# Two-layer attention and short-convolution trunk with top-k key selection

A Trainium2 kernel in raw Bass, and a series of changes to it. Each change is traced through the code, then its result is given.

The kernel keeps the activations in SBUF and runs a loop over two layers on all engines at once. For each weight tile SP loads `ST[s]`, ACT copies its high part to `WH[s]`, Pool subtracts to get `WL[s]`, PE multiplies into `PS[s]`, and ACT or DVE empties `PS[s]` and raises `evac_done[s]`. In the prompt attention loop ACT copies one chunk of `Q` into `QST`, PE forms logits in `PB`, DVE takes the maximum, ACT the exponential, DVE the normalisation, and PE the transposes and value products, while gate products are woven in between. Many tensors are views laid over shared arenas such as `r_u` and `r_sg`. Semaphores with counts computed from layer, head and step order the handovers, and DVE orders most of its own dependent steps through `own.link`.

## The inputs

The reference program's inputs, by name, type and shape:

~~~text
x_prompt: float32 [1, 512, 1024]
x_sample: float32 [8, 4, 1024]
cache_k: float32 [2, 160, 128, 2, 128]
cache_v: float32 [2, 160, 128, 2, 128]
cache_idx_k: float32 [2, 160, 128, 64]
state_conv: float32 [2, 8, 2, 1024]
page_table: int32 [8, 16]
meta_tokens: float32 [16, 1024]
w_in: float32 [2, 1024, 7240]
conv_w: float32 [2, 3, 1024]
w_attn_out: float32 [2, 1024, 1024]
w_conv_out: float32 [2, 1024, 1024]
w_o: float32 [2, 1024, 1024]
ln1_g: float32 [2, 1024]
ln1_b: float32 [2, 1024]
w_up: float32 [2, 1024, 4096]
w_down: float32 [2, 4096, 1024]
ln2_g: float32 [2, 1024]
ln2_b: float32 [2, 1024]
~~~

## The kernel

This version passes the check below. Parts that the changes do not touch are left out, as marked.

~~~python
from contextlib import ExitStack, contextmanager
import concourse.bass as bass
from concourse import mybir
F32 = mybir.dt.float32
F32R = mybir.dt.float32r
BF16 = mybir.dt.bfloat16
I32 = mybir.dt.int32
U32 = mybir.dt.uint32
ACT = mybir.ActivationFunctionType
ALU = mybir.AluOpType
AX_X = mybir.AxisListType.X
P = 128
DM = 1024
KC = DM // P
DEPTH = 2
SEQ, N_META = 512, 16
RP = SEQ + N_META
NB, NS = 8, 4
RS = NB * NS
R = RP + RS
RH = R // 2
HEADS, KVH, HD = 8, 2, 128
GRP = HEADS // KVH
IH, ID = 8, 64
ROT, IDX_ROT = HD // 4, ID // 4
LAYER_LINKS, HEAD_LINKS = 384, 23
KV_W = KVH * HD
PAST, PAGE = 2048, 128
NPG = PAST // PAGE
TPP = PAST // P
KEYS_S = PAST + RS
TOPK_P, TOPK_S = SEQ // 4, 256
CW = 3
DFF = 4096
NG = DFF // DM
P_TOTAL = 7240
COL_Q, COL_K, COL_V, COL_QI, COL_KI = 0, 1024, 1280, 1536, 2048
COL_H, COL_BG, COL_CG, COL_GA, COL_GB = 2120, 3144, 4168, 5192, 6216
UE_W = 2 + RP + NB * (2 + NS)
ALPHA = float((2 * DEPTH) ** 0.25)
EPS = 1e-5
SC_HD = float(HD) ** -0.5
SC_WI = float(IH) ** -0.5 * float(ID) ** -0.5
NEG_KEY = -3.0e38
NEG_TAKEN = -3.3e38
NEG_CUT = -3.2e38
NEG_MASK = -1.0e30
TILES = [(0, 128), (128, 128), (256, 128), (384, 128), (512, 16), (528, 32)]
PTILES = TILES[:5]
KW = [min(c + 128, RP) for c, _ in PTILES]
USES = (73, 72)
QH, GA, GATES, CONV, AO, WO, MLP = -1, 0, 1, 5, 6, 7, 8
ORDER = (4, 0, 1, 2, 3)
def phase_use(s, ph):
    return (9, 8)[s] + 4 * ph
def gate_use(k, c):
    return k % 2, c * 2 + (phase_use(k % 2, GATES) + k // 2)
def keys(r):
    return (KW[r] + P - 1) // P
def apart(eng, started):
    eng.sem_inc(started, 1)
class Chain:
    def __init__(self, eng, sem, started):
        self.eng, self.sem, self.started, self.base, self.k = eng, sem, started, 0, 0
    def link(self, ins, alone=False):
        ins.then_inc(self.sem, 1)
        self.k += 1
        self.eng.wait_ge(self.sem, self.base + self.k)
        if alone:
            apart(self.eng, self.started)
    @contextmanager
    def fori(self, n, per):
        apart(self.eng, self.started)
        with self.eng.Fori(0, n) as i:
            base, k = self.base, self.k
            self.base, self.k = base + k + i * per, 0
            yield i
            assert self.k == per, (self.k, per)
        self.base, self.k = base, k + n * per
def trunk_program(nc, a):
    with ExitStack() as ctx:
        def sb(name, shape, dt):
            return ctx.enter_context(nc.sbuf_tensor(name, shape, dt))
        def arena(name, nbytes):
            off = (nc.sbuf_base + 31) // 32 * 32
            sb(name, [P, nbytes // 4], F32)
            return off
        def at(name, shape, dt, off):
            return nc.alloc_sbuf_tensor_at(name, shape, dt, offset=off)
        BIG = KC * R * 4
        X = sb("X", [P, KC, R], F32)
# ... lines 92 to 94 left out
        KVB = [[at(f"KVB{h}{b4}", [P, TPP // 2, KV_W], F32, (off_axh, off_axl, off_ahh, off_ahl)[2 * h + b4 // 2]
                   + b4 % 2 * (TPP // 2 * KV_W * 4)) for b4 in range(4)] for h in range(2)]
        IKB = [at(f"IKB{g}", [P, 4, TPP, ID], F32, o) for g, o in enumerate((off_ahh, off_ahl))]
        RELU_S = [at(f"RELU_S{g}", [P, KEYS_S], F32, o) for g, o in enumerate((off_ahh, off_ahl))]
        off_q = arena("r_q", BIG)
        Q = at("Q", [P, KC, R], F32, off_q)
        SD = at("SD", [P, R], F32, off_q)
        RSTD = at("RSTD", [P, R], F32, off_q + 4 * R)
        off_sg = arena("r_sg", BIG)
        SG = at("SG", [P, KC, R], F32, off_sg)
        QI = at("QI", [P, 4, R], F32, off_sg)
        KIT = [at(f"KIT{i}", [P, 512], F32, off_sg + 4 * 4 * R + i * 2048) for i in range(4)]
        SQ = at("SQ", [P, KC, R], F32, off_sg)
        off_bb = arena("r_bb", BIG)
        BB = at("BB", [P, KC, R], F32, off_bb)
        TK, o = [None], off_bb
        for r in range(1, 5):
            TK.append(at(f"TK{r}", [P, KW[r]], F32, o))
            o += 4 * KW[r]
        KNS = [at(f"KNS{i}", [P, KV_W], F32, o + 1024 * i) for i in range(2)]
        RELU_P = [at(f"RELU_P{i}", [P, RP], F32, o + 2048 + 2112 * i) for i in range(2)]
        ROPE = at("ROPE", [P, R], F32, o + 2048 + 4224)
        off_u = arena("r_u", 14528)
        UE = at("UE", [P, UE_W], F32, off_u)
        CY = at("CY", [P, R], F32, off_u + 2336)
        ICOS, ISIN = at("ICOS", [P, R], F32, off_u), at("ISIN", [P, R], F32, off_u + 2240)
        QCOS, QSIN = at("QCOS", [32, R], F32, off_u + 4480), at("QSIN", [32, R], F32, off_u + 6720)
        KI, KD = at("KI", [P, R], F32, off_u + 8960), at("KD", [P, R], F32, off_u + 11200)
        QS = at("QS", [P, NB, IH, NS], F32, off_u + 13440)
        QST = at("QST", [P, RP], F32, off_u + 4576)
        PP = [at(f"PP{i}", [P, RP], F32, off_u + 6688 + 2112 * i) for i in range(2)]
        PPT = [at(f"PPT{i}", [P, w], F32, off_u + 10912 + 2048 * i) for i, w in enumerate((512, 384))]
        MS = at("MS", [RS, KEYS_S], BF16, off_u)
        QP = at("QP", [P, NB, KVH, HEADS, NS], F32, off_u + 4160)
        KTR = [at(f"KTR{i}", [P, 512], F32, off_u + 6208 + 2048 * i) for i in range(4)]
        MT = [at(f"MT{i}", [P, R], F32, off_u + 2240 * i) for i in range(4)]
        NAT = [at(f"NAT{i}", [P, DM], F32, off_u + 4096 * i) for i in range(2)]
        ST = [sb(f"ST{s}", [P, KC, P], F32) for s in range(2)]
        WH = [sb(f"WH{s}", [P, KC, P], F32R) for s in range(2)]
        WL = [sb(f"WL{s}", [P, KC, P], F32R) for s in range(2)]
        KT = sb("KT", [P, KVH, R], F32)
        VN = sb("VN", [P, 6, KV_W], F32)
        off_m = arena("r_m", 2 * sum(KW[1:]) + 4 * KEYS_S)
        MP, o = [None], off_m
        for r in range(1, 5):
            MP.append(at(f"MP{r}", [P, KW[r]], BF16, o))
            o += 2 * KW[r]
        TKS = at("TKS", [RS, KEYS_S], F32, o)
        PS_S = at("PS_S", [P, KEYS_S], F32, off_m)
        O_S = at("O_S", [P, KV_W], F32, off_m + 8320)
        VT = at("VT", [P, KVH, R], F32, off_m)
        PALL = at("PALL", [P, P], F32, off_m + 1024)
        SCN = at("SCN", [P, P], F32, off_m + 2 * 4 * R)
        SELF = at("SELF", [RS, 2, P], F32, off_m)
        off_w = arena("r_w", 6 * (ID + IH) * 4)
        WKN = at("WKN", [P, 6, ID + IH], F32, off_w)
        CSN = at("CSN", [P, 2, P], F32, off_w)
        ident = sb("ident", [P, P], F32)
        identb = sb("identb", [P, P], BF16)
        caus = sb("caus", [P, P], F32)
        causb = sb("causb", [P, P], BF16)
        ones = sb("ones", [P, P], F32)
        selb = sb("selb", [RS, 2, P], BF16)
# ... lines 158 to 160 left out
        PTT = sb("PTT", [P, 112], F32)
        PL = sb("PL", [P, 56], F32)
        SCT = sb("SCT", [P, P], F32)
        CSO = sb("CSO", [P, 18, KC], F32)
        WIB = sb("WIB", [P, 2, RS], F32)
        PTB = sb("PTB", [P, NB], I32)
        SEG = sb("SEG", [P, 1], F32)
        IDX = sb("IDX", [P, NB], U32)
        IDXH = sb("IDXH", [P, 2, NB], U32)
# ... lines 170 to 173 left out
        PS = [ctx.enter_context(nc.psum_tensor(f"PS{s}", [P, 2, 512], F32)) for s in range(2)]
        PB = ctx.enter_context(nc.psum_tensor("PB", [P, 4, 512], F32))
        def sem(name):
            return ctx.enter_context(nc.semaphore(name))
# ... lines 178 to 181 left out
        evac_done = [sem(f"evac_done{s}") for s in range(2)]
        started = sem("started")
        a_ready = sem("a_ready")
        dve_own = sem("dve_own")
        const_in, x_in = sem("const_in"), [sem(f"x_in{i}") for i in range(2)]
        setup_t, setup_e = sem("setup_t"), sem("setup_e")
        params_t = sem("params_t")
        idx_ready, tables_in, state_in, ik_in = sem("idx_ready"), sem("tables_in"), sem("state_in"), sem("ik_in")
        qi_roped, ki_ready, kv_ready, q_ready = sem("qi_roped"), sem("ki_ready"), sem("kv_ready"), sem("q_ready")
        ki_t, ki_e, wi_mm, wib_ready = sem("ki_t"), sem("ki_e"), sem("wi_mm"), sem("wib_ready")
        kv_t, kv_e = sem("kv_t"), sem("kv_e")
        out_small = sem("out_small")
        out_k, out_v = [sem(f"out_k{i}") for i in range(2)], sem("out_v")
        sc_mm, sc_relu, sc_acc = sem("sc_mm"), sem("sc_relu"), sem("sc_acc")
        kit_t, kit_e, ss_step, ss_mm, ss_relu = (sem("kit_t"), sem("kit_e"), sem("ss_step"), sem("ss_mm"),
                                                 sem("ss_relu"))
        w_mm, tks_past, tks_ready, ue_init = sem("w_mm"), sem("tks_past"), sem("tks_ready"), sem("ue_init")
        cso_ready, cso_t, cso_e, out_c = sem("cso_ready"), sem("cso_t"), sem("cso_e"), sem("out_c")
        mp_ready = sem("mp_ready")
# ... lines 201 to 220 left out
        n_rows = a["cache_k"].shape[1] * (PAGE // TPP)
        def rope_swap(half):
            return [(j + half) % (2 * half) if j < 2 * half else j for j in range(32)]
        @block.sync
        def _(sp):
            def load(s, n, src):
                sp.wait_ge(lo_done[s], n + 1)
                sp.dma_start(ST[s][:, :, :], src).then_inc(loaded[s], 16)
            def wcol(v, l, col):
                return v[bass.ds(l, 1), :, :, bass.ds(col, P)].rearrange("o p c n -> (o p) c n")
# ... lines 231 to 252 left out
            with sp.Fori(0, DEPTH) as l:
                def use(s, n):
                    return l * USES[s] + n
                load(0, use(0, 1), wcol(w_in_v, l, COL_QI + 2 * P))
# ... lines 257 to 291 left out
            def rest(s, n):
                pool.wait_ge(hi_done[s], n + 1)
                pool.tensor_tensor(WL[s][:, :, :], ST[s][:, :, :], WH[s][:, :, :].bitcast(F32),
                                   ALU.subtract).then_inc(lo_done[s], 1)
# ... lines 296 to 319 left out
                def gather(g, h, rows):
                    for b4 in range(4):
                        b = 4 * g + b4
                        pool.indirect_dma_start(KVB[h][b4][:].rearrange("p t d -> p (t d)"), None, rows,
                                                bass.IndirectOffsetOnAxis(ap=IDXH[:, h, b:b + 1], axis=0)
                                                ).then_inc(kv_in[h][b4], 16)
                def products_done(ph):
                    for s in range(2):
                        pool.wait_ge(mm_done[s], l * USES[s] + phase_use(s, ph) + 1)
                        apart(pool, started)
# ... lines 330 to 357 left out
        def _(pe):
# ... lines 359 to 384 left out
            with pe.Fori(0, DEPTH) as l:
                def use(s, n):
                    return l * USES[s] + n
# ... lines 388 to 435 left out
                def ik_transposes(t):
                    g, jh, j = t // 8, t // 4 % 2, t % 4
                    if t >= 4:
                        pe.wait_ge(kit_e, l * 16 + t - 3)
                    for i in range(4):
                        tok = 8 * jh + 2 * i
                        tr = pe.transpose(PB[:, j, P * i:P * i + P],
                                          IKB[g][:, j, tok:tok + 2, :].rearrange("p t d -> p (t d)"), ident[:, :])
                    tr.then_inc(kit_t, 1)
# ... lines 445 to 486 left out
                for n in range(KVH):
                    apart(pe, started)
                    with pe.Fori(0, GRP) as i:
                        c = i + GRP * n
                        H = l * HEADS + c
                        def gate(k):
                            s, u = gate_use(k, c)
                            unit(s, l * USES[s] + u, AXh, AXl)
                        def p_logits(i):
                            r = ORDER[i]
                            c0, m = PTILES[r]
                            pe.wait_ge(lp_exp, H * 5 + 2 + (0, 1, 1, 2, 3)[i])
                            apart(pe, started)
                            msk = causb if r == 0 else MP[r]
                            for k0 in range(0, KW[r], 512):
                                k1 = min(k0 + 512, KW[r])
                                bank = PB[0:m, (0, 0, 1, 0, 1)[i] + k0 // 512, 0:k1 - k0]
                                pe.matmul(bank, identb[0:m, 0:m], msk[0:m, k0:k1], start=True, stop=False)
                                mm = pe.matmul(bank, QST[:, c0:c0 + m], KT[:, n, k0:k1], start=False, stop=True)
                            mm.then_inc(lp_mm, 1)
                        def p_transposes(i):
                            r = ORDER[i]
                            m = PTILES[r][1]
                            pe.wait_ge(pp_norm, H * 5 + i + 1)
                            if i > 0:
                                pe.wait_ge(pp_e, H * 5 + i)
                            apart(pe, started)
                            for kt in range(keys(r)):
                                k1 = min(P, KW[r] - P * kt)
                                tr = pe.transpose(PB[0:k1, 2, m * kt:m * kt + m], PP[i % 2][0:m, P * kt:P * kt + k1],
                                                  ident[0:m, 0:m])
                            tr.then_inc(pp_t, 1)
# ... lines 519 to 521 left out
                            pe.wait_ge(pp_e, H * 5 + i + 1)
                            pe.wait_ge(op_e, H * 5 + i + 2)
                            apart(pe, started)
                            for kt in range(keys(r)):
                                k1 = min(P, KW[r] - P * kt)
                                mm = pe.matmul(PB[:, 3, 0:m], VN[0:k1, kt, HD * n:HD * n + HD],
                                               PPT[i % 2][0:k1, m * kt:m * kt + m], start=(kt == 0),
                                               stop=(kt == keys(r) - 1))
                            mm.then_inc(op_mm, 1)
                        pe.wait_ge(qst_done, H + 1)
                        p_logits(0)
                        gate(0)
                        p_transposes(0)
                        p_logits(1)
                        p_logits(2)
                        gate(1)
                        p_transposes(1)
                        p_logits(3)
                        p_values(0)
# ... lines 541 to 561 left out
                for s in range(2):
                    pe.wait_ge(evac_done[s], use(s, phase_use(s, AO)) + 1)
                banks = [PS[0][:, 0, :], PS[0][:, 1, :], PS[1][:, 0, :]]
                new_l = PS[1][:, 1, 0:RS]
                out_s = PS[1][:, 1, KV_W:2 * KV_W]
                for g in range(2):
                    def evacuated(t):
                        pe.wait_ge((kt_ea, kt_ed)[t % 2], l * 32 + 16 * g + t // 2 + 1)
# ... lines 570 to 609 left out
                    def pt_transposes(c):
                        w, kn = (4, P) if c < 4 else (1, RS)
                        pe.wait_ge(ls_exp, l * 10 + 5 * g + (c + 2 if c < 4 else 1))
                        if c >= 3:
                            pe.wait_ge(pt_e, l * 10 + 5 * g + c - 2)
# ... lines 615 to 685 left out
        def _(act):
            def high(s, n):
                act.wait_ge(loaded[s], n * 16 + 16)
                act.wait_ge(mm_done[s], n + 1)
                act.copy(WH[s][:, :, :], ST[s][:, :, :]).then_inc(hi_done[s], 1)
            def halves(dst):
                return dst.rearrange("p (h r) -> p h r", h=2)
            def evac(s, n, fn):
                high(s, n + 1)
                act.wait_ge(mm_done[s], n + 2)
                apart(act, started)
                fn().then_inc(evac_done[s], 1)
            for s in range(2):
                high(s, 0)
# ... lines 700 to 710 left out
            with act.Fori(0, DEPTH) as l:
                def use(s, n):
                    return l * USES[s] + n
                act.wait_ge(a_ready, l * 72 + 8)
# ... lines 715 to 726 left out
                act.copy(WKN[0:16, 4, :], PB[0:16, 0, 320:392])
                act.copy(WKN[0:RS, 5, :], PB[0:RS, 0, 400:472]).then_inc(ki_e, 1)
                act.wait_ge(ki_e, l + 1)
                act.dma_start(a["o_ik"][bass.ds(l, 1), 0, 0:512, :].rearrange("o (t p) d -> (o p) t d", p=P),
# ... lines 731 to 735 left out
                for t, (c0, n) in enumerate(TILES):
# ... lines 737 to 739 left out
                    act.copy(KNS[t % 2][0:n, :], PB[0:n, 2 + t % 2, 0:256])
                    act.copy(VN[0:n, t, :], PB[0:n, 2 + t % 2, 256:512]).then_inc(kv_e, 1)
                    act.wait_ge(kv_e, l * 6 + t + 1)
                    apart(act, started)
# ... lines 744 to 750 left out
                    act.dma_start(vd, VN[0:n, t, :]).then_inc(out_v, 16)
                act.wait_ge(q_ready, l + 1)
                j = 0
                for r in range(1, 5):
# ... lines 755 to 763 left out
                def relu_group(g):
                    act.wait_ge(ss_step, l * 4 + 2 * g + 2)
                    for par in range(2):
                        e = act.activation(RELU_S[g][:, 1024 * par:1024 * par + 1024],
                                           PS[par][:, :, :].rearrange("p j t -> p (j t)"), ACT.Relu)
                    e.then_inc(ss_relu, 1)
                for t in range(16):
                    act.wait_ge(kit_t, l * 16 + t + 1)
                    if t >= 4:
                        act.wait_ge(ss_step, l * 4 + t // 4)
                    act.copy(KIT[t % 4][:, :], PB[:, t % 4, :]).then_inc(kit_e, 1)
                    if t == 11:
                        relu_group(0)
# ... lines 777 to 788 left out
                def minus_exp(s, n, dst, c):
                    evac(s, n, lambda: act.activation(halves(dst[:, bass.ds(c, 1), :].rearrange("p o r -> p (o r)")),
                                                      PS[s][:, :, 0:RH], ACT.Exp, scale=-1.0))
                apart(act, started)
                with act.Fori(0, 4) as i:
                    for s in range(2):
                        minus_exp(s, l * USES[s] + i + phase_use(s, GA), SG, i * 2 + s)
                act.wait_ge(ue_init, l + 1)
                act.wait_ge(out_k[0], l * 48 + 48)
                act.wait_ge(out_k[1], l * 48 + 48)
                act.wait_ge(mp_ready, l + 1)
                apart(act, started)
                with act.Fori(0, KC) as c:
                    H = l * HEADS + c
                    def gate_n(k):
                        s, u = gate_use(k, c)
                        return s, l * USES[s] + u
                    def high_only(k):
                        s, n = gate_n(k)
                        high(s, n + 1)
                    def h_rows():
                        s, n = gate_n(2)
                        act.wait_ge(evac_done[s], n)
                        s = gate_n(0)[0]
                        act.copy(UE[:, 2:2 + RH], PS[s][:, 0, 0:RH])
                        act.copy(UE[:, 2 + RH:2 + RP], PS[s][:, 1, 0:RP - RH])
                        return act.copy(UE[:, 2 + RP:UE_W].rearrange("p (b t) -> p b t", t=6)[:, :, 2:6],
                                        PS[s][:, 1, RP - RH:RH].rearrange("p (b t) -> p b t", t=NS))
                    def p_exp(i):
                        r = ORDER[i]
                        m = PTILES[r][1]
                        col = 512 * (0, 0, 1, 0, 1)[i]
                        act.wait_ge(lp_max, H * 5 + i + 1)
                        act.wait_ge(pp_t, H * 5 + i + (2 if i == 0 else 1))
                        act.activation(PP[i % 2][0:m, 0:KW[r]],
                                       PB[0:m].rearrange("p b k -> p (b k)")[:, col:col + KW[r]],
                                       ACT.Exp, bias=stp[0:m, i % 2, 0:1], scale=SC_HD,
                                       accum_out=stp[0:m, i % 2, 1:2]).then_inc(lp_exp, 1)
                    def p_out(i):
                        c0, m = PTILES[ORDER[i]]
                        act.wait_ge(op_mm, H * 5 + i + 3)
                        apart(act, started)
                        act.copy(Q[:, bass.ds(c, 1), c0:c0 + m].rearrange("p o r -> p (o r)"),
                                 PB[:, 3, 0:m]).then_inc(op_e, 1)
                    apart(act, started)
                    act.copy(QST[:, :], Q[:, bass.ds(c, 1), 0:RP].rearrange("p o r -> p (o r)")).then_inc(qst_done, 1)
                    p_exp(0)
                    s, n = gate_n(0)
                    evac(s, n, h_rows)
                    p_exp(1)
                    p_exp(2)
                    high_only(1)
                    p_out(0)
                    p_exp(3)
                    p_out(1)
                    high_only(2)
                    p_exp(4)
                    p_out(2)
                    s, n = gate_n(3)
                    minus_exp(s, n, BB, c)
                    p_out(3)
                    p_out(4)
                act.wait_ge(cso_t, l + 1)
                act.wait_ge(out_small, l * 48 + 48)
                act.copy(CSN[:, 0, :], PB[:, 0, 0:P])
                act.copy(CSN[0:16, 1, :], PB[0:16, 0, P:2 * P]).then_inc(cso_e, 1)
                act.wait_ge(cso_e, l + 1)
                act.dma_start(a["o_cs"][bass.ds(l, 1)].rearrange("o b t (c d) -> (o b t c) d", d=P),
# ... lines 857 to 865 left out
                for g in range(2):
                    for t in range(0, 32, 2):
                        act.wait_ge(kt_t, l * 64 + 32 * g + t + 1)
                        if t >= 4:
                            act.wait_ge(kt_mm, l * 16 + 8 * g + t // 4)
                        act.copy(KTR[t % 4][:, :], banks[t % 3]).then_inc(kt_ea, 1)
                    act.wait_ge(ls_max, l * 2 + g + 1)
                    for c in (4, 0, 1, 2, 3):
# ... lines 874 to 919 left out
            for t, (c0, n) in enumerate([(16 + P * j, P) for j in range(4)] + [(RP, RS)]):
                act.wait_ge(y_t, t + 1)
                if t >= 2:
                    act.wait_ge(out_y[t % 2], 16 * (t // 2))
                act.copy(NAT[t % 2][0:n, :], PS[t % 2][0:n].rearrange("p b k -> p (b k)")).then_inc(y_e, 1)
                act.wait_ge(y_e, t + 1)
                dst = a["o_y"][0, P * t:P * t + P, :] if t < 4 else a["o_ys"].rearrange("b s d -> (b s) d")
# ... lines 927 to 929 left out
            for i in range(2):
                act.wait_ge(out_k[i], DEPTH * 48)
        def apart_drain(eng):
            apart(eng, started)
            return eng.drain()
        @block.vector
        def _(dve):
# ... lines 937 to 944 left out
            def half_rows():
                for h in range(2):
                    e = dve.tensor_scalar(IDXH[:, h, :], IDX[:, :], 2.0, float(h), ALU.mult, ALU.add)
                return e
# ... lines 949 to 953 left out
            def split(hi, lo, src):
                own.link(dve.tensor_copy(hi, src))
                dve.tensor_tensor(lo, src, hi.bitcast(F32), ALU.subtract).then_inc(a_ready, 1)
            def chunk(t, c):
                return t[:, bass.ds(c, 1), :].rearrange("p o r -> p (o r)")
            def halves(v):
                return v.rearrange("p (h r) -> p h r", h=2)
            with own.fori(KC, 1) as c:
                split(chunk(AXh, c), chunk(AXl, c), chunk(X, c))
            with own.fori(DEPTH, LAYER_LINKS) as l:
                def use(s, n):
                    return l * USES[s] + n
                def rope(v, cos, sin, mask, tmp):
                    apart(dve, started)
                    own.link(dve.stream_shuffle(tmp, v, mask))
                    dve.tensor_tensor(v, v, cos, ALU.mult)
                    own.link(dve.tensor_tensor(tmp, tmp, sin, ALU.mult))
                    own.link(dve.tensor_tensor(v, v, tmp, ALU.add))
                own.link(dve.tensor_copy(PL[:, :], PTT[:, bass.ds(l * 56, 56)]))
                dve.wait_ge(tables_in, l * 64 + 64)
                for c in range(4):
                    dve.wait_ge(evac_done[c % 2], use(c % 2, c // 2) + 2)
                    rope(QI[:, c, :], ICOS[:, :], ISIN[:, :], rope_swap(IDX_ROT // 2), ROPE[:, :])
                for hp in range(2):
# ... lines 978 to 980 left out
                e.then_inc(qi_roped, 1)
                dve.wait_ge(evac_done[0], use(0, 2) + 2)
                rope(KI[0:ID, :], ICOS[0:ID, :], ISIN[0:ID, :], rope_swap(IDX_ROT // 2), ROPE[0:ID, :])
                dve.tensor_copy(KD[0:ID, :], KI[0:ID, :])
                dve.tensor_copy(KD[ID:P, :], KI[0:ID, :]).then_inc(ki_ready, 1)
                for h in range(KVH):
                    dve.wait_ge(evac_done[h], use(h, 3 - h) + 2)
                    rope(KT[0:32, h, :], QCOS[:, :], QSIN[:, :], rope_swap(ROT // 2), ROPE[0:32, :])
                apart_drain(dve).then_inc(kv_ready, 1)
                dve.wait_ge(ki_e, l + 1)
                dve.tensor_scalar(WKN[:, 1:4, ID:ID + IH], WKN[:, 1:4, ID:ID + IH], SC_WI, None, ALU.mult)
                own.link(dve.tensor_scalar(WKN[0:16, 4, ID:ID + IH], WKN[0:16, 4, ID:ID + IH], SC_WI, None, ALU.mult))
                dve.wait_ge(wi_mm, l + 1)
                dve.tensor_copy(SCT[:, :], PB[:, 1, P:2 * P])
                for g in range(2):
                    e = dve.scalar_tensor_tensor(WIB[:, g, :], PB[:, 1, 0:RS], SC_WI, pick[:, g, :], ALU.mult, ALU.mult)
                e.then_inc(wib_ready, 1)
                for c in range(KC):
                    s = c % 2
                    dve.wait_ge(evac_done[s], use(s, phase_use(s, QH) + c // 2 + 2))
                    rope(Q[0:32, c, :], QCOS[:, :], QSIN[:, :], rope_swap(ROT // 2), ROPE[0:32, :])
                apart_drain(dve).then_inc(q_ready, 1)
                j = 0
                for r in range(1, 5):
                    c0, n = PTILES[r]
                    for h in range(IH):
                        dve.wait_ge(sc_relu, l * 32 + j + 1)
                        if j > 0:
                            dve.wait_ge(sc_acc, l * 32 + j)
                        w = WKN[0:n, r, ID + h:ID + h + 1]
                        if h == 0:
# ... lines 1012 to 1018 left out
                def take_eight(rows):
                    for i, (tk, n) in enumerate(rows):
                        e = dve.max(top[0:n, i, :], tk)
                    own.link(e, alone=True)
                    for i, (tk, n) in enumerate(rows):
                        e = dve.match_replace(tk, top[0:n, i, :], tk, NEG_TAKEN)
                    own.link(e, alone=True)
# ... lines 1026 to 1039 left out
                dve.scalar_tensor_tensor(TKS[:, PAST:KEYS_S], newok[:, :], NEG_KEY, PB[0:RS, 1, 0:RS],
                                         ALU.mult, ALU.add).then_inc(tks_ready, 1)
                dve.wait_ge(tks_ready, l + 1)
                dve.memset(UE[:, 0:2], 0.0).then_inc(ue_init, 1)
                past_t = UE[:, 2 + RP:UE_W].rearrange("p (b t) -> p b t", t=6)
                state = SCT[:, :].rearrange("p (b t c) -> p b t c", b=NB, c=KC)
                with own.fori(KC, HEAD_LINKS) as c:
                    H = l * HEADS + c
                    def gate_n(k):
                        s, u = gate_use(k, c)
                        return s, l * USES[s] + u
                    def p_max(i):
                        r = ORDER[i]
                        m = PTILES[r][1]
                        col = 512 * (0, 0, 1, 0, 1)[i]
                        dve.wait_ge(lp_mm, H * 5 + i + 1)
                        dve.wait_ge(lp_exp, H * 5 + i + (2 if i == 0 else 1))
                        own.link(dve.tensor_reduce(
                            stp[0:m, i % 2, 2:3],
                            PB[0:m].rearrange("p b k -> p (b k)")[:, col:col + KW[r]], AX_X, ALU.max))
                        dve.tensor_scalar(stp[0:m, i % 2, 0:1], stp[0:m, i % 2, 2:3], -SC_HD, None, ALU.mult
                                          ).then_inc(lp_max, 1)
                    def p_norm(i):
                        r = ORDER[i]
                        m = PTILES[r][1]
                        dve.wait_ge(lp_exp, H * 5 + i + 3)
                        own.link(dve.reciprocal(stp[0:m, i % 2, 3:4], stp[0:m, i % 2, 1:2]))
                        dve.tensor_scalar(PP[i % 2][0:m, 0:KW[r]], PP[i % 2][0:m, 0:KW[r]], stp[0:m, i % 2, 3:4],
                                          None, ALU.mult).then_inc(pp_norm, 1)
                    def p_turned(i):
                        r = ORDER[i]
                        m = PTILES[r][1]
                        full = (KW[r] // P) * m
                        dve.wait_ge(pp_t, H * 5 + i + 3)
                        dve.wait_ge(op_mm, H * 5 + i + (2 if i == 0 else 1))
                        if KW[r] % P:
                            dve.tensor_copy(PPT[i % 2][0:KW[r] % P, full:full + m], PB[0:KW[r] % P, 2, full:full + m])
                        dve.tensor_copy(PPT[i % 2][:, 0:full], PB[:, 2, 0:full]).then_inc(pp_e, 1)
                    def s_top():
                        own.link(dve.max(top[0:RS, 0, :], TKS[:, :]), alone=True)
                    def s_take():
                        own.link(dve.match_replace(TKS[:, :], top[0:RS, 0, :], TKS[:, :], NEG_TAKEN), alone=True)
                    def gate_c():
                        s, n = gate_n(1)
                        dve.wait_ge(evac_done[gate_n(0)[0]], gate_n(0)[1] + 2)
                        dve.wait_ge(mm_done[s], n + 2)
                        for u, z in ((UE[:, 2:2 + RH], PS[s][:, 0, 0:RH]),
                                     (UE[:, 2 + RH:2 + RP], PS[s][:, 1, 0:RP - RH]),
                                     (past_t[:, :, 2:6], PS[s][:, 1, RP - RH:RH].rearrange("p (b t) -> p b t", t=NS))):
                            e = dve.tensor_tensor(u, z, u, ALU.mult)
                        e.then_inc(evac_done[s], 1)
                        dve.wait_ge(evac_done[s], n + 2)
                        dve.tensor_copy(CSO[:, 16:18, bass.ds(c, 1)].rearrange("p t o -> p (t o)"), UE[:, RP:RP + 2])
                        dve.tensor_copy(CSO[:, 0:16, bass.ds(c, 1)].rearrange("p (b t) o -> p b (t o)", t=2),
                                        past_t[:, :, 4:6])
                    def short_conv():
                        w = [PL[:, bass.ds(c + (32 + KC * t), 1)] for t in range(CW)]
                        cys = CY[:, RP:R].rearrange("p (b t) -> p b t", t=NS)
                        dve.tensor_scalar(CY[:, 0:RP], UE[:, 0:RP], w[0], None, ALU.mult)
                        own.link(dve.tensor_scalar(cys, past_t[:, :, 0:NS], w[0], None, ALU.mult))
                        for t in range(1, CW):
                            dve.scalar_tensor_tensor(CY[:, 0:RP], UE[:, t:t + RP], w[t], CY[:, 0:RP], ALU.mult, ALU.add)
                            own.link(dve.scalar_tensor_tensor(cys, past_t[:, :, t:t + NS], w[t], cys, ALU.mult, ALU.add))
                    def gate_b():
                        s, n = gate_n(2)
                        dve.wait_ge(mm_done[s], n + 2)
                        dve.tensor_tensor(halves(CY[:, :]), PS[s][:, :, 0:RH], halves(CY[:, :]), ALU.mult
                                          ).then_inc(evac_done[s], 1)
                        dve.wait_ge(evac_done[s], n + 2)
                        split(chunk(AHh, c), chunk(AHl, c), CY[:, :])
                    own.link(dve.tensor_copy(past_t[:, :, 0:2],
# ... lines 1111 to 1125 left out
                    gate_c()
                    p_norm(3)
                    s_top()
                    short_conv()
                    apart(dve, started)
                    s_take()
                    p_max(4)
                    p_turned(3)
                    p_norm(4)
                    s_top()
                    gate_b()
                    s_take()
                    p_turned(4)
                apart_drain(dve).then_inc(cso_ready, 1)
                own.link(dve.memset(QP[:, :, :, :, :], 0.0))
                for n in range(KVH):
                    e = dve.tensor_copy(QP[:, :, n, GRP * n:GRP * n + GRP, :],
                                        Q[:, GRP * n:GRP * n + GRP, RP:R].rearrange("p h (b s) -> p b h s", s=NS))
                e.then_inc(qp_ready, 1)
                def sigmoid(v):
                    own.link(dve.tensor_scalar(v, v, 1.0, None, ALU.add), alone=True)
                    own.link(dve.reciprocal(v, v))
                for s in range(2):
                    dve.wait_ge(evac_done[s], use(s, phase_use(s, CONV) + 1))
                with own.fori(4, 4) as i:
                    for s in range(2):
                        sigmoid(chunk(BB, i * 2 + s))
                        n = l * USES[s] + i + phase_use(s, CONV)
                        dve.wait_ge(mm_done[s], n + 2)
                        bb = halves(chunk(BB, i * 2 + s))
                        dve.tensor_tensor(bb, PS[s][:, :, 0:RH], bb, ALU.mult).then_inc(evac_done[s], 1)
                dve.tensor_scalar(MS[:, 0:PAST].rearrange("r (i p) -> r i p", p=P),
                                  TKS[:, 0:PAST].rearrange("r (p i) -> r i p", p=P), NEG_CUT, NEG_MASK,
# ... lines 1159 to 1162 left out
                def split_heads(c0, c1):
                    with own.fori(c1 - c0, 1) as c:
                        hi, lo, q = (chunk(t, c + c0)[:, 0:RP] for t in (AXh, AXl, Q))
                        own.link(dve.tensor_copy(hi, q))
                        dve.tensor_tensor(lo, q, hi.bitcast(F32), ALU.subtract)
                for g in range(2):
                    for t in range(1, 32, 2):
                        dve.wait_ge(kt_t, l * 64 + 32 * g + t + 1)
                        if t >= 4:
                            dve.wait_ge(kt_mm, l * 16 + 8 * g + t // 4)
                        dve.tensor_copy(KTR[t % 4][:, :], banks[t % 3]).then_inc(kt_ed, 1)
                        if t in (11, 19, 27):
                            c = (t - 11) // 8
                            dve.wait_ge(ls_mm, l * 10 + 5 * g + (c if c < 2 else 3) + 1)
                            dve.reduce_max(st[:, c:c + 1], PB[:, c, :], AX_X)
                            if c == 2:
                                dve.reduce_max(st[:, 4:5], PS[1][:, 1, 0:RS], AX_X)
                    dve.wait_ge(ls_mm, l * 10 + 5 * g + 5)
                    own.link(dve.reduce_max(st[:, 3:4], PB[:, 3, :], AX_X))
                    own.link(dve.reduce_max(st[:, 13:14], st[:, 0:5], AX_X))
                    dve.tensor_scalar(st[:, 5:6], st[:, 13:14], -SC_HD, None, ALU.mult).then_inc(ls_max, 1)
                    for c in range(5):
                        dve.wait_ge(pt_t, l * 10 + 5 * g + c + 1)
# ... lines 1186 to 1194 left out
                        split_heads(0, 3)
                    dve.wait_ge(pv_mm, l * 10 + 5 * g + 5)
                    dve.tensor_scalar(O_S[:, :], PS[1][:, 1, KV_W:2 * KV_W], st[:, 12:13], None, ALU.mult
                                      ).then_inc(os_e, 1)
                split_heads(3, KC)
                dve.wait_ge(ot_e, l * 2 + 2)
                own.link(dve.tensor_copy(AXh[:, :, RP:R], Q[:, :, RP:R]))
                dve.tensor_tensor(AXl[:, :, RP:R], Q[:, :, RP:R], AXh[:, :, RP:R].bitcast(F32), ALU.subtract
                                  ).then_inc(a_ready, KC)
                with own.fori(4, 2 * 4) as i:
                    for s in range(2):
                        sigmoid(chunk(SG, i * 2 + s))
                        n = l * USES[s] + i + phase_use(s, AO)
                        dve.wait_ge(mm_done[s], n + 2)
                        dve.tensor_tensor(halves(MT[s][:, :]), PS[s][:, :, 0:RH], halves(chunk(SG, i * 2 + s)), ALU.mult
                                          ).then_inc(evac_done[s], 1)
                        dve.wait_ge(evac_done[s], n + 2)
                        own.link(dve.tensor_tensor(MT[s][:, :], MT[s][:, :], chunk(BB, i * 2 + s), ALU.add))
                        split(chunk(AHh, i * 2 + s), chunk(AHl, i * 2 + s), MT[s][:, :])
                apart(dve, started)
                with dve.Fori(0, 4) as i:
                    for s in range(2):
# ... lines 1217 to 1219 left out
                        dve.scalar_tensor_tensor(x, x, ALPHA, PS[s][:, :, 0:RH], ALU.mult, ALU.add
                                                 ).then_inc(evac_done[s], 1)
                def layer_norm(j):
                    for s in range(2):
                        dve.wait_ge(evac_done[s], use(s, phase_use(s, MLP + 8 * j) + 1))
                    for h in range(2):
                        dve.wait_ge(ln_sum, l * 4 + 2 * j + h + 1)
# ... lines 1227 to 1242 left out
                with own.fori(NG, 4 * 2 * 1) as g:
                    with own.fori(4, 2 * 1) as i:
                        for s in range(2):
                            n = l * USES[s] + g * 8 + i + phase_use(s, MLP)
                            dve.wait_ge(relu_h, l * 32 + g * 8 + i * 2 + s + 1)
                            dve.scalar_tensor_tensor(halves(MT[2 + s][:, :]), PS[s][:, :, 0:RH], 0.0, halves(MT[s][:, :]),
                                                     ALU.max, ALU.mult).then_inc(evac_done[s], 1)
                            dve.wait_ge(evac_done[s], n + 2)
                            split(chunk(AHh, i * 2 + s), chunk(AHl, i * 2 + s), MT[2 + s][:, :])
                    apart(dve, started)
                    with dve.Fori(0, 4) as i:
                        for s in range(2):
                            n = l * USES[s] + g * 8 + i + phase_use(s, MLP + 1)
                            dve.wait_ge(mm_done[s], n + 2)
                            dve.wait_ge(evac_done[s], n + 1)
                            x = halves(chunk(X, i * 2 + s))
                            dve.tensor_tensor(x, x, PS[s][:, :, 0:RH], ALU.add).then_inc(evac_done[s], 1)
                own.link(dve.tensor_scalar(IDX[:, :], IDX[:, :], float(n_rows), None, ALU.add))
                half_rows().then_inc(idx_ready, 1)
                layer_norm(1)
def constants():
    import numpy as np
    f = np.float32
    pos = np.concatenate([np.arange(RP), np.tile(PAST + np.arange(NS), NB)]).astype(f)
    def table(rot, width):
        half = rot // 2
        inv = (f(500000.0) ** (-np.arange(half, dtype=f) * f(2.0) / f(rot))).astype(f)
        ang = (pos[None, :] * inv[:, None]).astype(f)
        cos, sin = np.ones((width, R), f), np.zeros((width, R), f)
        cos[:half] = cos[half:rot] = np.cos(ang)
        sin[:half], sin[half:rot] = -np.sin(ang), np.sin(ang)
        return cos, sin
# ... lines 1275 to 1295 left out
_INS = ["x_prompt", "x_sample", "cache_k", "cache_v", "cache_idx_k", "state_conv", "page_table", "meta_tokens",
        "w_in", "conv_w", "w_attn_out", "w_conv_out", "w_o", "ln1_g", "ln1_b", "w_up", "w_down", "ln2_g", "ln2_b"]
_OUTS = [("o_y", (1, SEQ, DM)), ("o_ys", (NB, NS, DM)), ("o_k", (DEPTH, 1, RP, KVH, HD)), ("o_v", (DEPTH, 1, RP, KVH, HD)),
         ("o_ik", (DEPTH, 1, RP, ID)), ("o_c", (DEPTH, 1, CW - 1, DM)), ("o_ks", (DEPTH, NB, NS, KVH, HD)),
         ("o_vs", (DEPTH, NB, NS, KVH, HD)), ("o_iks", (DEPTH, NB, NS, ID)), ("o_cs", (DEPTH, NB, CW - 1, DM))]
def kernel(**inputs):
# ... lines 1302 to 1309 left out
    for name, v in data.items():
        arrays[f"in_{name}_dram"] = v
        aps[name] = nc.dram_tensor(f"in_{name}_dram", v.shape, _mybir.dt.from_np(v.dtype), kind="ExternalInput").ap()
    for name, shape in _OUTS:
        aps[name] = nc.dram_tensor(f"{name}_dram", shape, F32, kind="ExternalOutput").ap()
# ... lines 1315 to 1318 left out
~~~

## The check

Each version is built for the chip and then run in the instruction-level simulator with its race detector on. The run must end, and the outputs must be finite and agree with the reference within bounds. A version can fail by a data race (a PSUM bank conflict among them), a semaphore race, a deadlock, NaN or inf, wrong values, a read of memory that it has not written, or a refusal by the build. The simulator fills memory that was never written with NaN and refuses most reads of bytes that still belong to an earlier tile.

## Change 1, to the kernel above

~~~diff
--- before.py
+++ after.py
@@ -101,6 +101,7 @@
         SD = at("SD", [P, R], F32, off_q)
         RSTD = at("RSTD", [P, R], F32, off_q + 4 * R)
         off_sg = arena("r_sg", BIG)
+        QN = at("QN", [P, KC + 1, R], F32, off_q)
         SG = at("SG", [P, KC, R], F32, off_sg)
         QI = at("QI", [P, 4, R], F32, off_sg)
         KIT = [at(f"KIT{i}", [P, 512], F32, off_sg + 4 * 4 * R + i * 2048) for i in range(4)]
@@ -528,7 +529,7 @@
                                                PPT[i % 2][0:k1, m * kt:m * kt + m], start=(kt == 0),
                                                stop=(kt == keys(r) - 1))
                             mm.then_inc(op_mm, 1)
-                        pe.wait_ge(qst_done, H + 1)
+                        pe.wait_ge(qst_done, l * (HEADS + 1) + c + 1)
                         p_logits(0)
                         gate(0)
                         p_transposes(0)
@@ -798,6 +799,8 @@
                 act.wait_ge(out_k[1], l * 48 + 48)
                 act.wait_ge(mp_ready, l + 1)
                 apart(act, started)
+                act.copy(QST[:, :], Q[:, 0, 0:RP]).then_inc(qst_done, 1)
+                apart(act, started)
                 with act.Fori(0, KC) as c:
                     H = l * HEADS + c
                     def gate_n(k):
@@ -830,8 +833,6 @@
                         apart(act, started)
                         act.copy(Q[:, bass.ds(c, 1), c0:c0 + m].rearrange("p o r -> p (o r)"),
                                  PB[:, 3, 0:m]).then_inc(op_e, 1)
-                    apart(act, started)
-                    act.copy(QST[:, :], Q[:, bass.ds(c, 1), 0:RP].rearrange("p o r -> p (o r)")).then_inc(qst_done, 1)
                     p_exp(0)
                     s, n = gate_n(0)
                     evac(s, n, h_rows)
@@ -843,6 +844,7 @@
                     p_out(1)
                     high_only(2)
                     p_exp(4)
+                    act.copy(QST[:, :], QN[:, bass.ds(c + 1, 1), 0:RP].rearrange("p o r -> p (o r)")).then_inc(qst_done, 1)
                     p_out(2)
                     s, n = gate_n(3)
                     minus_exp(s, n, BB, c)
@@ -987,6 +989,11 @@
                     dve.wait_ge(evac_done[h], use(h, 3 - h) + 2)
                     rope(KT[0:32, h, :], QCOS[:, :], QSIN[:, :], rope_swap(ROT // 2), ROPE[0:32, :])
                 apart_drain(dve).then_inc(kv_ready, 1)
+                for c in range(KC):
+                    s = c % 2
+                    dve.wait_ge(evac_done[s], use(s, phase_use(s, QH) + c // 2 + 2))
+                    rope(Q[0:32, c, :], QCOS[:, :], QSIN[:, :], rope_swap(ROT // 2), ROPE[0:32, :])
+                apart_drain(dve).then_inc(q_ready, 1)
                 dve.wait_ge(ki_e, l + 1)
                 dve.tensor_scalar(WKN[:, 1:4, ID:ID + IH], WKN[:, 1:4, ID:ID + IH], SC_WI, None, ALU.mult)
                 own.link(dve.tensor_scalar(WKN[0:16, 4, ID:ID + IH], WKN[0:16, 4, ID:ID + IH], SC_WI, None, ALU.mult))
@@ -995,11 +1002,6 @@
                 for g in range(2):
                     e = dve.scalar_tensor_tensor(WIB[:, g, :], PB[:, 1, 0:RS], SC_WI, pick[:, g, :], ALU.mult, ALU.mult)
                 e.then_inc(wib_ready, 1)
-                for c in range(KC):
-                    s = c % 2
-                    dve.wait_ge(evac_done[s], use(s, phase_use(s, QH) + c // 2 + 2))
-                    rope(Q[0:32, c, :], QCOS[:, :], QSIN[:, :], rope_swap(ROT // 2), ROPE[0:32, :])
-                apart_drain(dve).then_inc(q_ready, 1)
                 j = 0
                 for r in range(1, 5):
                     c0, n = PTILES[r]
@@ -1132,11 +1134,13 @@
                     p_max(4)
                     p_turned(3)
                     p_norm(4)
+                    gate_b()
+                    p_turned(4)
                     s_top()
-                    gate_b()
                     s_take()
-                    p_turned(4)
                 apart_drain(dve).then_inc(cso_ready, 1)
+                for s in range(2):
+                    dve.wait_ge(evac_done[s], use(s, phase_use(s, CONV) + 1))
                 own.link(dve.memset(QP[:, :, :, :, :], 0.0))
                 for n in range(KVH):
                     e = dve.tensor_copy(QP[:, :, n, GRP * n:GRP * n + GRP, :],
@@ -1145,8 +1149,6 @@
                 def sigmoid(v):
                     own.link(dve.tensor_scalar(v, v, 1.0, None, ALU.add), alone=True)
                     own.link(dve.reciprocal(v, v))
-                for s in range(2):
-                    dve.wait_ge(evac_done[s], use(s, phase_use(s, CONV) + 1))
                 with own.fori(4, 4) as i:
                     for s in range(2):
                         sigmoid(chunk(BB, i * 2 + s))
@@ -1171,6 +1173,12 @@
                         if t >= 4:
                             dve.wait_ge(kt_mm, l * 16 + 8 * g + t // 4)
                         dve.tensor_copy(KTR[t % 4][:, :], banks[t % 3]).then_inc(kt_ed, 1)
+                        if g == 0:
+                            v = SG[:, t // 4, :]
+                            if t % 4 == 1:
+                                own.link(dve.tensor_scalar(v, v, 1.0, None, ALU.add))
+                            else:
+                                own.link(dve.reciprocal(v, v))
                         if t in (11, 19, 27):
                             c = (t - 11) // 8
                             dve.wait_ge(ls_mm, l * 10 + 5 * g + (c if c < 2 else 3) + 1)
@@ -1201,9 +1209,8 @@
                 own.link(dve.tensor_copy(AXh[:, :, RP:R], Q[:, :, RP:R]))
                 dve.tensor_tensor(AXl[:, :, RP:R], Q[:, :, RP:R], AXh[:, :, RP:R].bitcast(F32), ALU.subtract
                                   ).then_inc(a_ready, KC)
-                with own.fori(4, 2 * 4) as i:
-                    for s in range(2):
-                        sigmoid(chunk(SG, i * 2 + s))
+                with own.fori(4, 2 * 2) as i:
+                    for s in range(2):
                         n = l * USES[s] + i + phase_use(s, AO)
                         dve.wait_ge(mm_done[s], n + 2)
                         dve.tensor_tensor(halves(MT[s][:, :]), PS[s][:, :, 0:RH], halves(chunk(SG, i * 2 + s)), ALU.mult
~~~

The change has ACT fill `QST` one head ahead through a new view `QN`, moves the `Q` rope earlier, and moves the `SG` sigmoid steps into the `KTR` loop. Two things are to be checked: whether `QN[:, bass.ds(c + 1, 1), 0:RP]` reads only written, correctly ordered bytes on the last trip, and whether the `QP` memset starts only after the last `QST` copy has finished.

`QN` starts at `off_q`, as `Q` does, so its chunks 0 to 7 are the chunks of `Q`. `r_q` holds 17,920 bytes, eight chunks of 2,240, so chunk 8, taken in trip 7, is chunk 0 of `SG`, which ACT's `minus_exp` wrote earlier. All these bytes are written, but under the names `Q` and `SG`; the diff uses `QN` only as a source. Already in trip 0 the copy takes chunk 1, whose partitions 0 to 31 were written by the line beginning `rope(Q[0:32, c, :]`. The check refuses most reads of bytes that belong to another tensor, this copy's among them.

`QP` (2,048 bytes from `off_u + 4160`) overlaps `QST` (from `off_u + 4576`). Before the memset DVE waits for `evac_done[1]` at `l * 72 + 29`, raised by head 7's `minus_exp`, which ACT issues behind the last `QST` copy. The Trainium skill, page "PSUM — Partial Sum Buffer", calls ScalarE's queue strict FIFO, so this place holds.

Only the simulator's ownership rule is broken: a chip would read the right rows in chunks 1 to 7, and no head uses the last copy.

Verdict: it reads memory that it has not written, or goes out of bounds.

Result: the version read memory that it had not written, or went out of bounds.

~~~text
RuntimeError: Attempt to read data for sbuf tensor QN_68 (id: 32) accessed memory that's potentially conflicting with
  - Q_65 (line 89, 
~~~

## Change 2, to the kernel above

~~~diff
--- before.py
+++ after.py
@@ -1145,8 +1145,6 @@
                 def sigmoid(v):
                     own.link(dve.tensor_scalar(v, v, 1.0, None, ALU.add), alone=True)
                     own.link(dve.reciprocal(v, v))
-                for s in range(2):
-                    dve.wait_ge(evac_done[s], use(s, phase_use(s, CONV) + 1))
                 with own.fori(4, 4) as i:
                     for s in range(2):
                         sigmoid(chunk(BB, i * 2 + s))
~~~

The change removes the two DVE waits on `evac_done` that stand before the loop that applies `sigmoid` to `BB`. Two things are to be checked: whether DVE is already ordered behind the `minus_exp` writes of the `BB` chunks it takes before its first `mm_done` waits, and whether the `mm_done` waits inside the loop order the remaining `BB` chunks behind their writes.

ACT writes chunk `c` of `BB` in trip `c`, with `minus_exp(s, n, BB, c)` behind `p_exp(4)` and ahead of `p_out(3)`. In trip 7 DVE's `p_norm(4)` waits for `lp_exp` at `H * 5 + 7`, which is 40l + 42. With the two counts that the first `p_logits(0)` needs in advance, that is `p_exp(4)` of head 7. On ACT it stands behind the `minus_exp` of trips 0 to 6, and the Trainium skill, page "PSUM — Partial Sum Buffer", calls ScalarE's queue strict FIFO. Chunks 0 to 6, including the two that DVE takes first, are therefore written before the loop starts.

Chunk 7 is taken at `i` = 3, `s` = 1, after `dve.wait_ge(mm_done[s], n + 2)` for slot 0, use 29. Slot 0's gate uses are 13 to 28, two per trip, so use 29 follows PE's whole head loop. There the fifth `p_values` of head 7, which `p_out(4)` needs, waits for `op_e` at 40l + 41. With two counts in advance that is `p_out(3)`, issued behind the `minus_exp` of chunk 7. The `mm_done` wait thus covers the last chunk.

Verdict: it passes the check.

Result: the version passed the check.

## Change 3, to the kernel above

~~~diff
--- before.py
+++ after.py
@@ -528,7 +528,7 @@
                                                PPT[i % 2][0:k1, m * kt:m * kt + m], start=(kt == 0),
                                                stop=(kt == keys(r) - 1))
                             mm.then_inc(op_mm, 1)
-                        pe.wait_ge(qst_done, H + 1)
+                        pe.wait_ge(qst_done, l * (HEADS + 1) + c + 1)
                         p_logits(0)
                         gate(0)
                         p_transposes(0)
@@ -798,6 +798,8 @@
                 act.wait_ge(out_k[1], l * 48 + 48)
                 act.wait_ge(mp_ready, l + 1)
                 apart(act, started)
+                act.copy(QST[:, :], Q[:, 0, 0:RP]).then_inc(qst_done, 1)
+                apart(act, started)
                 with act.Fori(0, KC) as c:
                     H = l * HEADS + c
                     def gate_n(k):
@@ -830,8 +832,6 @@
                         apart(act, started)
                         act.copy(Q[:, bass.ds(c, 1), c0:c0 + m].rearrange("p o r -> p (o r)"),
                                  PB[:, 3, 0:m]).then_inc(op_e, 1)
-                    apart(act, started)
-                    act.copy(QST[:, :], Q[:, bass.ds(c, 1), 0:RP].rearrange("p o r -> p (o r)")).then_inc(qst_done, 1)
                     p_exp(0)
                     s, n = gate_n(0)
                     evac(s, n, h_rows)
@@ -843,6 +843,7 @@
                     p_out(1)
                     high_only(2)
                     p_exp(4)
+                    act.copy(QST[:, :], Q[:, bass.ds((c + 1) % KC, 1), 0:RP].rearrange("p o r -> p (o r)")).then_inc(qst_done, 1)
                     p_out(2)
                     s, n = gate_n(3)
                     minus_exp(s, n, BB, c)
@@ -987,6 +988,11 @@
                     dve.wait_ge(evac_done[h], use(h, 3 - h) + 2)
                     rope(KT[0:32, h, :], QCOS[:, :], QSIN[:, :], rope_swap(ROT // 2), ROPE[0:32, :])
                 apart_drain(dve).then_inc(kv_ready, 1)
+                for c in range(KC):
+                    s = c % 2
+                    dve.wait_ge(evac_done[s], use(s, phase_use(s, QH) + c // 2 + 2))
+                    rope(Q[0:32, c, :], QCOS[:, :], QSIN[:, :], rope_swap(ROT // 2), ROPE[0:32, :])
+                apart_drain(dve).then_inc(q_ready, 1)
                 dve.wait_ge(ki_e, l + 1)
                 dve.tensor_scalar(WKN[:, 1:4, ID:ID + IH], WKN[:, 1:4, ID:ID + IH], SC_WI, None, ALU.mult)
                 own.link(dve.tensor_scalar(WKN[0:16, 4, ID:ID + IH], WKN[0:16, 4, ID:ID + IH], SC_WI, None, ALU.mult))
@@ -995,11 +1001,6 @@
                 for g in range(2):
                     e = dve.scalar_tensor_tensor(WIB[:, g, :], PB[:, 1, 0:RS], SC_WI, pick[:, g, :], ALU.mult, ALU.mult)
                 e.then_inc(wib_ready, 1)
-                for c in range(KC):
-                    s = c % 2
-                    dve.wait_ge(evac_done[s], use(s, phase_use(s, QH) + c // 2 + 2))
-                    rope(Q[0:32, c, :], QCOS[:, :], QSIN[:, :], rope_swap(ROT // 2), ROPE[0:32, :])
-                apart_drain(dve).then_inc(q_ready, 1)
                 j = 0
                 for r in range(1, 5):
                     c0, n = PTILES[r]
@@ -1132,11 +1133,13 @@
                     p_max(4)
                     p_turned(3)
                     p_norm(4)
+                    gate_b()
+                    p_turned(4)
                     s_top()
-                    gate_b()
                     s_take()
-                    p_turned(4)
                 apart_drain(dve).then_inc(cso_ready, 1)
+                for s in range(2):
+                    dve.wait_ge(evac_done[s], use(s, phase_use(s, CONV) + 1))
                 own.link(dve.memset(QP[:, :, :, :, :], 0.0))
                 for n in range(KVH):
                     e = dve.tensor_copy(QP[:, :, n, GRP * n:GRP * n + GRP, :],
@@ -1145,8 +1148,6 @@
                 def sigmoid(v):
                     own.link(dve.tensor_scalar(v, v, 1.0, None, ALU.add), alone=True)
                     own.link(dve.reciprocal(v, v))
-                for s in range(2):
-                    dve.wait_ge(evac_done[s], use(s, phase_use(s, CONV) + 1))
                 with own.fori(4, 4) as i:
                     for s in range(2):
                         sigmoid(chunk(BB, i * 2 + s))
@@ -1171,6 +1172,12 @@
                         if t >= 4:
                             dve.wait_ge(kt_mm, l * 16 + 8 * g + t // 4)
                         dve.tensor_copy(KTR[t % 4][:, :], banks[t % 3]).then_inc(kt_ed, 1)
+                        if g == 0:
+                            v = SG[:, t // 4, :]
+                            if t % 4 == 1:
+                                own.link(dve.tensor_scalar(v, v, 1.0, None, ALU.add))
+                            else:
+                                own.link(dve.reciprocal(v, v))
                         if t in (11, 19, 27):
                             c = (t - 11) // 8
                             dve.wait_ge(ls_mm, l * 10 + 5 * g + (c if c < 2 else 3) + 1)
@@ -1201,9 +1208,8 @@
                 own.link(dve.tensor_copy(AXh[:, :, RP:R], Q[:, :, RP:R]))
                 dve.tensor_tensor(AXl[:, :, RP:R], Q[:, :, RP:R], AXh[:, :, RP:R].bitcast(F32), ALU.subtract
                                   ).then_inc(a_ready, KC)
-                with own.fori(4, 2 * 4) as i:
-                    for s in range(2):
-                        sigmoid(chunk(SG, i * 2 + s))
+                with own.fori(4, 2 * 2) as i:
+                    for s in range(2):
                         n = l * USES[s] + i + phase_use(s, AO)
                         dve.wait_ge(mm_done[s], n + 2)
                         dve.tensor_tensor(halves(MT[s][:, :]), PS[s][:, :, 0:RH], halves(chunk(SG, i * 2 + s)), ALU.mult
~~~

The change has ACT fill `QST` one head ahead with chunk `(c + 1) % KC` of `Q`, moves the `Q` rope earlier, and spreads the `SG` sigmoid over the `KTR` loop. Two things are to be checked: whether the last `QST` copy of a layer finishes before DVE clears `QP`, and whether each `QST` copy follows the last `p_logits` matmul that reads the previous head.

`QP` takes 2,048 bytes from `off_u + 4160` and overlaps `QST` at `off_u + 4576`. In trip 7 ACT issues the last `QST` copy, then `p_out(2)`, then `minus_exp` for gate 3: slot 1, use 27, which brings `evac_done[1]` to 72l + 29. The moved waits ask slot 1 for 72l + 28 + 1, the same count. The Trainium skill, page "PSUM — Partial Sum Buffer", calls ScalarE's queue strict FIFO with attached increments firing on completion, so the memset follows the copy.

Each copy in the loop stands behind `p_exp(4)`, which waits for `lp_max` at `H * 5 + 5`. DVE raises that after `lp_mm` has reached the same count, when all five `p_logits` of the head have finished with `QST`. Copies raise `qst_done` nine times per layer, and head `c` waits for 9l + c + 1, the copy of chunk `c`; the ninth serves no head.

For `SG`, odd `t` from 1 to 31 gives each of eight chunks its add, then its reciprocal: 16 links. The later loop loses 16, so `LAYER_LINKS` stays 384. The moved rope keeps its `evac_done` counts, and the printed waits behind them, in `evac`, `high`, `load` and `rest`, do not name `wib_ready`, the signal that the move delays.

Verdict: it passes the check.

Result: the version passed the check.

## Change 4, on top of change 3

~~~diff
--- before.py
+++ after.py
@@ -528,7 +528,7 @@
                                                PPT[i % 2][0:k1, m * kt:m * kt + m], start=(kt == 0),
                                                stop=(kt == keys(r) - 1))
                             mm.then_inc(op_mm, 1)
-                        pe.wait_ge(qst_done, l * (HEADS + 1) + c + 1)
+                        pe.wait_ge(qst_done, H + 1)
                         p_logits(0)
                         gate(0)
                         p_transposes(0)
~~~

The change sets the PE wait on `qst_done` before `p_logits(0)` back to `H + 1`, with the `QST` copies left as they are. Two things are to be checked: whether `H + 1` counts the `QST` copy of the same head in every layer, and whether any other PE wait orders `p_logits(0)` behind that copy at the start of a layer.

ACT raises `qst_done` once before `act.Fori(0, KC)` and once in each of eight trips, so the copy that fills `QST` for head `c` is number 9l + c + 1. `H + 1` is 8l + c + 1. The two agree in layer 0. In layer 1 PE asks for 9 at head 0, and layer 0 alone has raised nine, so the copy for that head is not awaited.

That copy's own signal is `qst_done`. ACT's next work is `p_exp(0)`, which waits for `lp_max` at 41; DVE raises that after `lp_mm` reaches 41, through this very `p_logits(0)`. No later ACT work can therefore hold PE back. The `lp_exp` wait in `p_logits(0)` asks for 42, which layer 0 supplied.

`QST` covers `off_u + 4576` to 6688, inside `QCOS` from 4480 to 6720. DVE's `tables_in` wait grows by 64 per layer, so the tables are loaded again in layer 1. `p_logits(0)` reads columns 512 to 527 of `QST`, bytes 6624 to 6688, while they still belong to `QCOS`. A chip could use stale bytes as queries.

Verdict: it reads memory that it has not written, or goes out of bounds.

Result: the version read memory that it had not written, or went out of bounds.

~~~text
RuntimeError: Attempt to read data for sbuf tensor QST_94 (id: 60) accessed memory that's potentially conflicting with
  - QCOS_89 (line 89, 
~~~
